# A change to a kernel

A Trainium2 kernel in Tile for eight cores. Each change is traced through the code before it is run; then its result is given, and at the end why.

## The reference

~~~python
import jax, jax.numpy as jnp
from jax import lax
import numpy as np
D_MODEL = 1024
BATCH = 1
SEQ = 1024
DEPTH = 1
HEAD_DIM = 64
FOX_HEADS = 8
DIL_GROUPS = ((128, 1), (512, 4), (2048, 16))
DIL_HEADS_PER_GROUP = 4
DIL_HEADS = DIL_HEADS_PER_GROUP * len(DIL_GROUPS)
D_FF = 4 * D_MODEL
ROPE_THETA = 500000.0
ROPE_DIM = HEAD_DIM // 4
Q_BLOCK = 128
EPS = 1e-6
NEG_INF = -1e30
FOX_W = FOX_HEADS * HEAD_DIM
DIL_W = DIL_HEADS * HEAD_DIM
DIL_OUT_W = DIL_HEADS_PER_GROUP * HEAD_DIM
IN_SPLIT_SIZES = (FOX_W, FOX_W, FOX_W, FOX_HEADS, DIL_W, DIL_W, DIL_W, D_MODEL, D_MODEL)
D_IN = sum(IN_SPLIT_SIZES)
kernel_name = 'hybrid_fox_dilated_gated_block'
def _rms_norm(x, g):
    xf = x.astype(jnp.float32)
    y = xf * lax.rsqrt(jnp.mean(xf * xf, axis=-1, keepdims=True) + EPS)
    return (y * g.astype(jnp.float32)).astype(x.dtype)
def _partial_rope(x, positions):
    half = ROPE_DIM // 2
    inv_freq = jnp.power(jnp.float32(ROPE_THETA), -jnp.arange(half, dtype=jnp.float32) * 2.0 / ROPE_DIM)
    ang = positions.astype(jnp.float32)[:, None] * inv_freq[None, :]
    cos = jnp.cos(ang)[None, :, None, :]
    sin = jnp.sin(ang)[None, :, None, :]
    xf = x.astype(jnp.float32)
    x1 = xf[..., :half]
    x2 = xf[..., half:ROPE_DIM]
    out = jnp.concatenate([x1 * cos - x2 * sin, x2 * cos + x1 * sin, xf[..., ROPE_DIM:]], axis=-1)
    return out.astype(x.dtype)
def _fox_attention(q, k, v, log_f):
    B, S, H, D = q.shape
    nb = S // Q_BLOCK
    scale = D ** -0.5
    F = jnp.cumsum(log_f, axis=1)
    F_k = jnp.transpose(F, (0, 2, 1))[:, :, None, :]
    k_pos = jnp.arange(S)
    q_blocks = jnp.swapaxes(q.reshape(B, nb, Q_BLOCK, H, D), 0, 1)
    F_blocks = jnp.swapaxes(F.reshape(B, nb, Q_BLOCK, H), 0, 1)
    def one_block(args):
        q_blk, F_blk, i = args
        s = jnp.einsum('bqhd,bkhd->bhqk', q_blk, k, preferred_element_type=jnp.float32) * scale
        s = s + jnp.transpose(F_blk, (0, 2, 1))[..., None] - F_k
        q_pos = i * Q_BLOCK + jnp.arange(Q_BLOCK)
        mask = k_pos[None, :] <= q_pos[:, None]
        s = jnp.where(mask[None, None], s, NEG_INF)
        p = jax.nn.softmax(s, axis=-1)
        return jnp.einsum('bhqk,bkhd->bqhd', p.astype(v.dtype), v)
    out = lax.map(one_block, (q_blocks, F_blocks, jnp.arange(nb)))
    return jnp.swapaxes(out, 0, 1).reshape(B, S, H, D)
def _dilated_group(q, k, v, window, dilation):
    B, S, H, D = q.shape
    L = S // dilation
    W = window // dilation
    blk = W
    Lp = -(-L // blk) * blk
    nb = Lp // blk
    N = B * dilation
    scale = D ** -0.5
    def to_sub(t):
        t = jnp.transpose(t.reshape(B, L, dilation, H, D), (0, 2, 1, 3, 4)).reshape(N, L, H, D)
        t = jnp.pad(t, ((0, 0), (0, Lp - L), (0, 0), (0, 0)))
        return t.reshape(N, nb, blk, H, D)
    def with_prev(t):
        prev = jnp.pad(t[:, :-1], ((0, 0), (1, 0), (0, 0), (0, 0), (0, 0)))
        return jnp.concatenate([prev, t], axis=2)
    qs = to_sub(q)
    k2 = with_prev(to_sub(k))
    v2 = with_prev(to_sub(v))
    s = jnp.einsum('nbqhd,nbkhd->nbhqk', qs, k2, preferred_element_type=jnp.float32) * scale
    a = jnp.arange(blk)
    kk = jnp.arange(2 * blk)
    bidx = jnp.arange(nb)
    diff = blk + a[:, None] - kk[None, :]
    key_idx = bidx[:, None] * blk - blk + kk[None, :]
    mask = ((diff >= 0) & (diff <= W))[None, :, :] & (key_idx >= 0)[:, None, :]
    s = jnp.where(mask[None, :, None], s, NEG_INF)
    m = jnp.max(s, axis=-1, keepdims=True)
    p = jnp.exp(s - m)
    denom = jnp.sum(p, axis=-1, keepdims=True)
    lse = (m + jnp.log(denom))[..., 0]
    out = jnp.einsum('nbhqk,nbkhd->nbqhd', (p / denom).astype(v.dtype), v2)
    out = out.reshape(N, Lp, H, D)[:, :L]
    out = jnp.transpose(out.reshape(B, dilation, L, H, D), (0, 2, 1, 3, 4)).reshape(B, S, H, D)
    lse = jnp.transpose(lse, (0, 1, 3, 2)).reshape(N, Lp, H)[:, :L]
    lse = jnp.transpose(lse.reshape(B, dilation, L, H), (0, 2, 1, 3)).reshape(B, S, H)
    return out, lse
def _dilated_mixture(q, k, v):
    outs, lses = [], []
    for g, (window, dilation) in enumerate(DIL_GROUPS):
        sl = slice(g * DIL_HEADS_PER_GROUP, (g + 1) * DIL_HEADS_PER_GROUP)
        o, lse = _dilated_group(q[:, :, sl], k[:, :, sl], v[:, :, sl], window, dilation)
        outs.append(o)
        lses.append(lse)
    outs = jnp.stack(outs, axis=0)
    alpha = jax.nn.softmax(jnp.stack(lses, axis=0), axis=0)
    return jnp.sum(alpha[..., None].astype(outs.dtype) * outs, axis=0)
def setup_float32(seed: int = 0) -> dict:
    key = jax.random.key(0)
    ks = jax.random.split(key, 12)
    f32 = jnp.float32
    def nrm(k, shape, fan_in):
        return jax.random.normal(k, shape, f32) * (fan_in ** -0.5)
    return {
        'x': jax.random.normal(ks[0], (BATCH, SEQ, D_MODEL), f32),
        'norm_attn_g': 1.0 + 0.02 * jax.random.normal(ks[1], (DEPTH, D_MODEL), f32),
        'w_in': nrm(ks[2], (DEPTH, D_MODEL, D_IN), D_MODEL),
        'b_forget': 2.0 + 0.5 * jax.random.normal(ks[3], (DEPTH, FOX_HEADS), f32),
        'w_branch_a': nrm(ks[4], (DEPTH, FOX_W, D_MODEL), FOX_W),
        'w_branch_b': nrm(ks[5], (DEPTH, DIL_OUT_W, D_MODEL), DIL_OUT_W),
        'w_out': nrm(ks[6], (DEPTH, D_MODEL, D_MODEL), D_MODEL),
        'norm_mlp_g': 1.0 + 0.02 * jax.random.normal(ks[7], (DEPTH, D_MODEL), f32),
        'w_up': nrm(ks[8], (DEPTH, D_MODEL, D_FF), D_MODEL),
        'w_down': nrm(ks[9], (DEPTH, D_FF, D_MODEL), D_FF),
        'norm_final_g': 1.0 + 0.02 * jax.random.normal(ks[10], (D_MODEL,), f32),
    }
def reference_float32(x, norm_attn_g, w_in, b_forget, w_branch_a, w_branch_b, w_out,
              norm_mlp_g, w_up, w_down, norm_final_g):
    B, S, _ = x.shape
    positions = jnp.arange(S)
    split_points = [int(v) for v in np.cumsum(IN_SPLIT_SIZES)[:-1]]
    for l in range(DEPTH):
        h = _rms_norm(x, norm_attn_g[l])
        proj = h @ w_in[l]
        qa, ka, va, fa, qb, kb, vb, ga, gb = jnp.split(proj, split_points, axis=-1)
        log_f = jax.nn.log_sigmoid(fa.astype(jnp.float32) + b_forget[l].astype(jnp.float32))
        oa = _fox_attention(qa.reshape(B, S, FOX_HEADS, HEAD_DIM),
                            ka.reshape(B, S, FOX_HEADS, HEAD_DIM),
                            va.reshape(B, S, FOX_HEADS, HEAD_DIM), log_f)
        qb = _partial_rope(qb.reshape(B, S, DIL_HEADS, HEAD_DIM), positions)
        kb = _partial_rope(kb.reshape(B, S, DIL_HEADS, HEAD_DIM), positions)
        ob = _dilated_mixture(qb, kb, vb.reshape(B, S, DIL_HEADS, HEAD_DIM))
        ya = oa.reshape(B, S, FOX_W) @ w_branch_a[l]
        yb = ob.reshape(B, S, DIL_OUT_W) @ w_branch_b[l]
        mixed = jax.nn.sigmoid(ga) * ya + jax.nn.sigmoid(gb) * yb
        x = x + mixed @ w_out[l]
        h = _rms_norm(x, norm_mlp_g[l])
        x = x + jnp.square(jax.nn.relu(h @ w_up[l])) @ w_down[l]
    return _rms_norm(x, norm_final_g)
_drawn_inputs = setup_float32
def setup_float32(seed=0):
    import zlib
    import numpy as np
    out = dict(_drawn_inputs(seed))
    spreads = {}
    factors = {'norm_attn_g': 6.822, 'norm_mlp_g': 8.932, 'norm_final_g': 8.483}
    for name, (base, spread) in spreads.items():
        noise = np.random.default_rng([zlib.crc32(name.encode()), seed]).standard_normal(out[name].shape)
        drawn = base * np.exp(spread * noise) if base else spread * noise
        out[name] = __import__('jax').numpy.asarray(drawn.astype(out[name].dtype))
    for name, factor in factors.items():
        out[name] = (out[name] * factor).astype(out[name].dtype)
    return out
def setup_inputs():
    return {k: jnp.asarray(v).astype(jnp.bfloat16) for k, v in setup_float32(0).items()}
def reference(**inputs):
    out = reference_float32(**{k: v.astype(jnp.float32) for k, v in inputs.items()})
    return jax.tree.map(lambda v: v.astype(jnp.bfloat16), out)
~~~

## The kernel

This version passes the check below. Parts that the changes do not touch are left out, as marked.

~~~python
import numpy as np
import concourse.bass as bass
from concourse import mybir
F32 = mybir.dt.float32
BF16 = mybir.dt.bfloat16
F16 = mybir.dt.float16
ACT = mybir.ActivationFunctionType
ALU = mybir.AluOpType
AX = mybir.AxisListType
NEG = -1.0e30
EPS = 1e-6
NW = 15
GROUPS = [list(range(8))]
def input_shard_spec():
    return {}
def _np_bf16():
    import ml_dtypes
    return ml_dtypes.bfloat16
def _tables():
    i = np.arange(128)
    tau = np.where(i < 64, 2 * i, 2 * (i - 64) + 1)
    m = np.arange(128)
    out = {}
    out["ident"] = np.eye(128)
    ok = tau[None, :] <= tau[:, None]
    out["fS"] = np.where(ok, 0, NEG)
    out["fT"] = np.where(ok.T, 0, NEG)
    d = m[:, None] - m[None, :]
    g2 = [np.where((d % 8 == 0) & (d + 128 * j >= 0), 0, NEG) for j in (3, 2, 1, 0)]
    g1 = [np.where((d % 2 == 0) & (d + 128 * j >= 0) & (d + 128 * j <= 256), 0, NEG) for j in (0, 1, 2)]
    MS, MT = [], []
    for p in range(2):
        g0 = {}
        for e in (-1, 0, 1):
            diff = (2 * m + p)[:, None] - (128 * e + tau)[None, :]
            g0[e] = np.where((diff >= 0) & (diff <= 128), 0, NEG)
        blocks = g2 + [g0[0], g0[1], g1[0], g1[1], g0[-1], g1[2]]
        MS.append(np.concatenate(blocks, 1))
        MT.append(np.concatenate([b.T for b in blocks], 1))
    out["MS"] = np.stack(MS)
    out["MT"] = np.stack(MT)
    inv = np.power(np.float32(500000.0), -np.arange(8, dtype=np.float32) * 2.0 / 16)
    def cs(t):
        a = (t.astype(np.float32)[..., None] * inv).astype(np.float32)
        c, s_ = np.cos(a), np.sin(a)
        return np.concatenate([c, c, s_, s_], -1).astype(np.float32)
    ropeA = cs(128 * np.arange(8)[None, :] + tau[:, None]).reshape(128, 256)
    ropeB = np.stack([cs(2 * (128 * np.arange(4)[None, :] + m[:, None]) + p).reshape(128, 128) for p in range(2)])
    tri = (tau[:, None] <= tau[None, :]).astype(np.float32)
    return out, np.concatenate([tri, np.ones((128, 128), np.float32), ropeA], 1), ropeB
def kernel(tc, ins, outs):
    nc = tc.nc
    x = ins["x"]
    w_in = ins["w_in"][0].rearrange("(k p) c -> p k c", p=128)
    wa_d = ins["w_branch_a"][0].rearrange("(k p) c -> p k c", p=128)
    wb_d = ins["w_branch_b"][0].rearrange("(k p) c -> p k c", p=128)
    wo_d = ins["w_out"][0].rearrange("(k p) c -> p k c", p=128)
    wu_d = ins["w_up"][0].rearrange("(k p) c -> p k c", p=128)
    wd_d = ins["w_down"][0].rearrange("(k p) c -> p k c", p=128)
    out = outs[0]
    bf = _np_bf16()
    tabs, tri_np, ropeB_np = _tables()
    inl = {k: nc.inline_tensor(np.ascontiguousarray(v.astype(bf)), name="tb_" + k) for k, v in tabs.items()}
    qk_np = np.zeros((64, 5632), np.float16)
    qk_np[1:4, 0:1024] = 64.0
    qk_np[0, 2048:4096] = 64.0
    inl_qk = nc.inline_tensor(qk_np, name="tb_qk")
    inl_tri = nc.inline_tensor(np.ascontiguousarray(tri_np.astype(np.float32)), name="tb_tri")
    inl_rb = nc.inline_tensor(np.ascontiguousarray(ropeB_np), name="tb_ropeb")
    from contextlib import ExitStack
    st = ExitStack()
    with st:
        cst = st.enter_context(tc.sbuf_pool(name="cst", bufs=1))
        wk = st.enter_context(tc.sbuf_pool(name="wk", bufs=1))
        w8 = st.enter_context(tc.sbuf_pool(name="w8", bufs=NW))
        ps = st.enter_context(tc.psum_pool(name="ps", bufs=2))
        BUFS = {"s": 3, "t": 2, "v": 1, "m": 1, "g": 1}
        def P(tag, name, shape=(128, 512), dt=F32):
            return ps.tile(list(shape), dt, name=name, tag=tag, bufs=BUFS[tag])
        def slot(name, shape, dt=BF16):
            return w8.tile(list(shape), dt, name=name, tag="w")
        ld = nc.sync.dma_start
        st.enter_context(tc.manual_schedule())
        chain = []
        def after(ins, name):
            tc.add_manual_dep(ins.ins, name, mybir.DependencyInfo(mybir.DependencyClass.Sync, mybir.DependencyReason.DATA),
                              reason="pace")
        def bulk(out_, in_, gate=None):
            n = out_.shape[1] // 2
            for h in range(2):
                d = ld(out=out_[:, h * n:(h + 1) * n, :], in_=in_[:, h * n:(h + 1) * n, :])
                if len(chain) >= 2:
                    after(d, chain[-2].ins.name)
                if gate is not None:
                    after(d, gate.ins.name)
                chain.append(d)
        xt = []
        def load_x(R, n=1):
            xv = x[0, R * 128:(R + n) * 128, :].rearrange("(r i w) d -> w i r d", w=2, i=64)
            for w in range(2):
                (nc.scalar.dma_start if w and R == 0 else ld)(out=xs_[R // 4][w * 64:(w + 1) * 64, R % 4:R % 4 + n, :], in_=xv[w])
            for q in range(R, R + n):
                xt.append(xs_[q // 4][:, q % 4, :])
        nc.scalar.preload_act_table_set("natural_log_exp_and_others")
        wz = wk.tile([128, 512], BF16, name="wz")
        nc.vector.memset(wz[:], 0.0)
        for i in range(8):
            pz = P("t", "pz")
            nc.tensor.matmul(pz[:], wz[:, 0:128], wz[:], start=True, stop=True)
        xs_ = [slot("xA", [128, 4, 1024]), slot("xB", [128, 4, 1024])]
        load_x(0)
        ident = cst.tile([128, 128], BF16, name="ident")
        ld(out=ident[:], in_=inl["ident"][:, :])
        g1v = cst.tile([128, 8], BF16, name="g1v")
        ld(out=g1v[:], in_=ins["norm_attn_g"][0].rearrange("(k p) -> p k", p=128))
        load_x(1)
        load_x(2, 2)
        pid = nc.sync.partition_id()
        par = pid % 2
        hj = pid // 2
        f64 = pid * 64
        j64 = hj * 64
        QB, KB, VB = 1544, 2312, 3080
        GA = 3848
        WA = slot("WA", [128, 8, 336])
        WB = slot("WB", [128, 8, 448])
        def lw(t, c, off, n=64):
            ld(out=t[:, :, c:c + n], in_=w_in[:, :, bass.ds(off, n)], allow_slow_non_contiguous=True)
        lw(WA, 0, j64 + VB)
        lw(WA, 64, f64 + 1024)
        lw(WA, 128, j64 + KB)
        lw(WA, 192, pid + 1536, 1)
        bfor = cst.tile([128, 1], BF16, name="bfor")
        ld(out=bfor[:], in_=ins["b_forget"][0:1, bass.ds(pid, 1)].to_broadcast([128, 1]))
        load_x(4, 2)
        load_x(6, 2)
        lw(WA, 208, f64)
        lw(WA, 272, f64 + 512)
        hTa = slot("hTa", [128, 4, 1024], F16)
        hTb = slot("hTb", [128, 4, 1024], F16)
        hown = slot("hown", [128, 8, 512], F16)
        def hk(k):
            return (hTa if k < 4 else hTb)[:, k % 4, :]
        idh = cst.tile([128, 128], F16, name="idh")
        nhalf = cst.tile([128, 1], F32, name="nhalf")
        epsv = cst.tile([128, 1], F32, name="epsv")
        nc.vector.memset(nhalf[:], -0.5)
        nc.vector.memset(epsv[:], EPS)
        nc.vector.tensor_copy(idh[:], ident[:])
        QK = cst.tile([128, 5632], F16, name="QK")
        qf, kf, k0 = QK[:, 0:1024], QK[:, 1024:2048], QK[:, 2048:3072]
        k1, k2 = QK[:, 3072:3584], QK[:, 3584:4096]
        qD = QK[:, 4096:5632].rearrange("p (g c) -> p g c", g=3)
        aA = cst.tile([128, 8, 216], F16, name="aA")
        aB = cst.tile([128, 4, 450], F16, name="aB")
        F4 = cst.tile([128, 8, 4], F16, name="F4")
        xrA = wk.tile([128, 8, 65], F32, name="xrA")
        xrB = wk.tile([128, 4, 5, 16], F32, name="xrB")
        zf = wk.tile([128, 8], F32, name="zf")
        one8 = wk.tile([128, 8], F32, name="one8")
        G = nc.gpsimd
        def memsets():
            G.memset(aA[:].rearrange("p r (a c) -> p r a c", a=3)[:, :, 0:2, 64:65], 1.0)
            G.memset(aB[:, :, 384:385], 1.0)
            G.memset(aB[:, :, 449:450], 1.0)
            G.memset(F4[:, :, 0:1], 64.0)
            G.memset(one8[:], 1.0)
        wd = []
        def load_wd(i, gate=None):
            n_, c = i // 4, i % 4
            t = slot("wd%d" % i, [128, 8, 512])
            bulk(t[:], wd_d[:, c * 8:(c + 1) * 8, n_ * 512:(n_ + 1) * 512], gate)
            wd.append(t)
        dgs = {}
        def stats(R):
            ss = wk.tile([128, 1], F32, name="ss", tag="ss", bufs=4)
            junk = wk.tile([128, 1024], BF16, name="junk", tag="junk", bufs=2)
            nc.scalar.activation(junk[:], xt[R], ACT.Square, accum_out=ss[:])
            rr = wk.tile([128, 1], F32, name="rs", tag="rs", bufs=4)
            if R < 2:
                nc.scalar.activation(rr[:], ss[:], ACT.Ln, bias=epsv[:], scale=1.0 / 1024)
                nc.scalar.activation(rr[:], rr[:], ACT.Exp, scale=-0.5)
            else:
                G.tensor_scalar(ss[:], ss[:], 1.0 / 1024, EPS, ALU.mult, ALU.add)
                G.tensor_tensor(rr[:], ss[:], nhalf[:], ALU.pow)
            dgs[R] = rr
        def diag(R):
            dg = wk.tile([128, 128], F16, name="dg", tag="dg", bufs=4)
            nc.vector.tensor_scalar(dg[:], ident[:], dgs[R][:], None, ALU.mult)
            dgs[R] = dg
        def flip(R):
            t, dg = xt[R], dgs[R]
            pa, pb = P("s", "pxa", (128, 4, 128)), P("s", "pxb", (128, 4, 128))
            for k in range(8):
                nc.tensor.matmul((pa if k < 4 else pb)[:, k % 4, :], t[:, k * 128:(k + 1) * 128], dg[:], start=True, stop=True)
            cols = slice(R * 128, (R + 1) * 128)
            nc.vector.tensor_tensor(hTa[:, :, cols], pa[:], g1v[:, 0:4].unsqueeze(2).to_broadcast([128, 4, 128]), ALU.mult)
            nc.vector.tensor_tensor(hTb[:, :, cols], pb[:], g1v[:, 4:8].unsqueeze(2).to_broadcast([128, 4, 128]), ALU.mult)
        def owncopy(R):
            G.tensor_copy(hown[:, 0:4, R * 64:(R + 1) * 64], hTa[:, :, bass.ds(pv * 64 + R * 128, 64)])
            G.tensor_copy(hown[:, 4:8, R * 64:(R + 1) * 64], hTb[:, :, bass.ds(pv * 64 + R * 128, 64)])
        def projA(R):
            pA = P("t", "pA")
            for k in range(8):
                nc.tensor.matmul(pA[:, 0:193], hk(k)[:, R * 128:(R + 1) * 128], WA[:, k, 0:193], start=(k == 0), stop=(k == 7))
            nc.scalar.copy(aA[:, R, :].rearrange("p (a c) -> p a c", a=3)[:, :, 0:64], pA[:, 0:192].rearrange("p (a c) -> p a c", a=3))
            nc.scalar.copy(xrA[:, R, :], pA[:, 128:193])
        def projQK(h):
            pq = P("s", "pq")
            for k in range(8):
                nc.tensor.matmul(pq[:], WA[:, k, 208:336], hk(k)[:, h * 512:(h + 1) * 512], start=(k == 0), stop=(k == 7))
            nc.scalar.mul(qf[0:64, h * 512:(h + 1) * 512], pq[0:64, :], 0.125)
            nc.vector.tensor_copy(kf[0:64, h * 512:(h + 1) * 512], pq[64:128, :])
        for i, o_ in enumerate((QB, QB + 256, QB + 512, KB + 256, KB + 512, VB + 256, VB + 512)):
            lw(WB, i * 64, j64 + o_)
        pv = nc.gpsimd.partition_id() % 2
        ld(out=QK[64:128, :], in_=inl_qk[:, :])
        rB = cst.tile([128, 4, 32], F32, name="rB")
        ld(out=rB[:].rearrange("p a b -> p (a b)"), in_=inl_rb[bass.ds(par, 1), :, :].rearrange("o p c -> (o p) c"))
        tri = cst.tile([128, 512], F32, name="tri")
        ld(out=tri[:], in_=inl_tri[:, :])
        def rope(xr, cos, sin, o1, o2, shp, nm, lo, hi):
            A_ = wk.tile(shp, F32, name="rpA" + nm)
            B_ = wk.tile(shp, F32, name="rpB" + nm)
            G.tensor_tensor(A_[:], xr, cos, ALU.mult)
            G.tensor_tensor(B_[:], xr, sin, ALU.mult)
            G.tensor_tensor(o1, lo(A_), hi(B_), ALU.subtract)
            G.tensor_tensor(o2, hi(A_), lo(B_), ALU.add)
        def projB(b):
            pB = [None]
            def part(k0_, k1_):
                if k0_ == 0:
                    pB[0] = P("s", "pB")
                for k in range(k0_, k1_):
                    nc.tensor.matmul(pB[0][:, 0:448], hown[:, k, b * 128:(b + 1) * 128], WB[:, k, :], start=(k == 0), stop=(k == 7))
                if k1_ == 8:
                    nc.scalar.copy(aB[:, b, 0:384], pB[0][:, 0:384])
                    nc.scalar.copy(aB[:, b, 385:449], pB[0][:, 384:448])
                    nc.scalar.copy(xrB[:, b], pB[0][:, 0:320].rearrange("p (h d) -> p h d", d=64)[:, :, 0:16])
                    qk = aB[:, b, 0:320].rearrange("p (h d) -> p h d", d=64)
                    rope(xrB[:, b], rB[:, b, 0:16].unsqueeze(1).to_broadcast([128, 5, 16]),
                         rB[:, b, 16:32].unsqueeze(1).to_broadcast([128, 5, 16]),
                         qk[:, :, 0:8], qk[:, :, 8:16], [128, 5, 16], "b", lambda t: t[:, :, 0:8], lambda t: t[:, :, 8:16])
            return [lambda: part(0, 4), lambda: part(4, 8)]
        fillB = [projB(b) for b in range(4)]
        for R in range(4):
            stats(R)
            if R == 1:
                memsets()
        diag(0)
        diag(1)
        flip(0)
        diag(2)
        flip(1)
        for R in range(7):
            if R + 3 < 8:
                diag(R + 3)
            if R + 2 < 8:
                flip(R + 2)
            projA(R)
            if R + 4 < 8:
                stats(R + 4)
            owncopy(R)
            if R == 5:
                projQK(0)
        owncopy(7)
        fS = cst.tile([128, 128], BF16, name="fS")
        fT = cst.tile([128, 128], BF16, name="fT")
        ld(out=fS[:], in_=inl["fS"][:, :])
        ld(out=fT[:], in_=inl["fT"][:, :])
        MS = cst.tile([128, 1280], BF16, name="MS")
        MT = cst.tile([128, 1280], BF16, name="MT")
        ld(out=MS[:], in_=inl["MS"][bass.ds(par, 1), :, :].rearrange("o p c -> (o p) c"))
        ld(out=MT[:], in_=inl["MT"][bass.ds(par, 1), :, :].rearrange("o p c -> (o p) c"))
        wgb = slot("wgb", [128, 4096])
        wg = wgb[:, 0:2048].rearrange("p (k c) -> p k c", c=256)
        wb = wgb[:, 2048:4096].rearrange("p (k c) -> p k c", c=1024)
        for i in range(2):
            ld(out=wg[:, :, i * 128:(i + 1) * 128], in_=w_in[:, :, bass.ds(pid * 128 + (GA + i * 1024), 128)])
        xo = cst.tile([128, 1024], BF16, name="xo")
        xv = x[0, bass.ds(pid * 128, 128), :].rearrange("(i w) d -> w i d", w=2)
        for w in range(2):
            ld(out=xo[w * 64:(w + 1) * 64, :], in_=xv[w])
        wa = slot("wa", [128, 4, 1024])
        bulk(wa[:], wa_d)
        bulk(wb, wb_d)
        wo = []
        for n_ in range(2):
            t = slot("wo%d" % n_, [128, 8, 512])
            bulk(t[:], wo_d[:, :, n_ * 512:(n_ + 1) * 512])
            wo.append(t)
        g2v = cst.tile([128, 8], BF16, name="g2v")
        ld(out=g2v[:], in_=ins["norm_mlp_g"][0].rearrange("(k p) -> p k", p=128))
        gfv = cst.tile([128, 1024], BF16, name="gfv")
        ld(out=gfv[:], in_=ins["norm_final_g"][:].unsqueeze(0).to_broadcast([128, 1024]))
        wu = []
        def load_wu(c, gate=None):
            t = slot("wu%d" % c, [128, 8, 512])
            bulk(t[:], wu_d[:, :, c * 512:(c + 1) * 512], gate)
            wu.append(t)
        for c in range(4):
            load_wu(c)
        projA(7)
        rA = tri[:, 256:512].rearrange("p (r c) -> p r c", c=32)
        rope(xrA[:, :, 0:16], rA[:, :, 0:16], rA[:, :, 16:32], aA[:, :, 144:152], aA[:, :, 152:160], [128, 8, 16], "a",
             lambda t: t[:, :, 0:8], lambda t: t[:, :, 8:16])
        az = wk.tile([128, 8], F32, name="az")
        nc.vector.tensor_scalar(zf[:].unsqueeze(2), xrA[:, :, 64:65], bfor[:], None, ALU.add)
        nc.vector.tensor_scalar(az[:], zf[:], -1.0, None, ALU.mult)
        nc.vector.tensor_tensor(az[:], az[:], zf[:], ALU.min)
        nc.scalar.activation(az[:], az[:], ACT.Exp)
        nc.scalar.activation(az[:], az[:], ACT.Ln, bias=1.0)
        nc.scalar.preload_act_table_set("exp_and_others")
        lf = wk.tile([128, 8], F32, name="lf")
        nc.vector.scalar_tensor_tensor(lf[:], zf[:], 0.0, az[:], ALU.min, ALU.subtract)
        cs = wk.tile([128, 8], F32, name="cs")
        nc.vector.tensor_tensor_scan(cs[:], one8[:], lf[:], 0.0, ALU.mult, ALU.add)
        nc.vector.tensor_tensor(cs[:], cs[:], lf[:], ALU.subtract)
        projQK(1)
        load_wu(4)
        load_wu(5)
        pF = P("m", "pF")
        nc.tensor.matmul(pF[:, 0:8], tri[:, 0:128], lf[:], start=True, stop=False)
        nc.tensor.matmul(pF[:, 0:8], tri[:, 128:256], cs[:], start=False, stop=True)
        nF = wk.tile([128, 8], F32, name="nF")
        nc.vector.tensor_scalar(nF[:], pF[:, 0:8], -1.0 / 64, None, ALU.mult)
        for i in range(3):
            nc.vector.tensor_copy(F4[:, :, 1 + i], nF[:])
            if i < 2:
                nc.vector.tensor_tensor(nF[:], nF[:], F4[:, :, 1 + i], ALU.subtract)
        for f in fillB[0]:
            f()
        fill = fillB[1] + fillB[2] + fillB[3]
        gS = cst.tile([128, 8, 256], F16, name="gS")
        def gates(a, h):
            pg = [None]
            def part(k0_, k1_):
                if k0_ == 0:
                    pg[0] = P("s" if a == 0 else "g", "pg")
                for k in range(k0_, k1_):
                    nc.tensor.matmul(pg[0][:], wg[:, k, a * 128:(a + 1) * 128], hk(k)[:, h * 512:(h + 1) * 512], start=(k == 0), stop=(k == 7))
                if k1_ == 8:
                    nc.scalar.activation(gS[:, h * 4:h * 4 + 4, a * 128:(a + 1) * 128], pg[0][:].rearrange("p (s t) -> p s t", s=4), ACT.Tanh, scale=0.5)
            return [lambda: part(0, 4), lambda: part(4, 8)]
        for a in range(2):
            for h in range(2):
                fill += gates(a, h)
        def run_fill(n):
            for _ in range(min(n, len(fill))):
                fill.pop(0)()
        for h in range(2):
            pr = P("t", "pr")
            for b in range(4):
                nc.tensor.matmul(pr[64:68, b * 128:(b + 1) * 128], F4[:, h * 4 + b, :], idh[:], start=True, stop=True)
            (nc.scalar.copy if h else nc.vector.tensor_copy)(kf[64:68, h * 512:(h + 1) * 512], pr[64:68, :])
        def trK0():
            pt0 = P("v", "pt0", (128, 1024), F16)
            for R in range(8):
                nc.tensor.transpose(pt0[0:64, R * 128:(R + 1) * 128], aA[:, R, 144:208], idh[:])
            nc.scalar.copy(k0[0:64, :], pt0[0:64, :])
        def trB1():
            pt1 = P("v", "pt1", (128, 1024), F16)
            pt3 = P("m", "pt3", (128, 1024), F16)
            for b in range(4):
                nc.tensor.transpose(pt1[:, b * 128:(b + 1) * 128], aB[:, b, 0:128], idh[:])
                nc.tensor.transpose(pt3[:, b * 128:(b + 1) * 128], aB[:, b, 128:256], idh[:])
            nc.scalar.mul(qD[0:64, 0, :], pt1[0:64, 0:512], 0.125)
            nc.scalar.mul(qD[0:64, 1, :], pt1[64:128, 0:512], 0.125)
            nc.vector.tensor_scalar(qD[0:64, 2, :], pt3[0:64, 0:512], 0.125, None, ALU.mult)
            nc.vector.tensor_copy(k1[0:64, :], pt3[64:128, 0:512])
        def trB2():
            pt2 = P("v", "pt2", (128, 1024), F16)
            for b in range(4):
                nc.tensor.transpose(pt2[0:64, b * 128:(b + 1) * 128], aB[:, b, 256:320], idh[:])
            nc.vector.tensor_copy(k2[0:64, :], pt2[0:64, 0:512])
        po_cur = {}
        oF = cst.tile([64, 1024], BF16, name="oF")
        oD = cst.tile([64, 512], BF16, name="oD")
        def put_mrow(mx, q_ap, ncol):
            negm = wk.tile([128, 1], F16, name="negm", tag="negm", bufs=4)
            if ncol == 1:
                nc.vector.tensor_scalar(negm[:], mx[:, 0:1], -1.0 / 64, None, ALU.mult)
            elif ncol == 2:
                nc.vector.tensor_scalar(negm[:], mx[:, 0:1], mx[:, 1:2], -1.0 / 64, ALU.max, ALU.mult)
            else:
                nc.vector.tensor_scalar(mx[:, 0:1], mx[:, 0:1], mx[:, 1:2], None, ALU.max)
                nc.vector.tensor_scalar(negm[:], mx[:, 0:1], mx[:, 2:3], -1.0 / 64, ALU.max, ALU.mult)
            return negm
        class Fox:
            def __init__(self, b):
                self.b = b
            def s(self):
                b = self.b
                n = 128 * (b + 1)
                mx = wk.tile([128, 4], F32, name="mx", tag="mx", bufs=4)
                nb_ = 0
                for c0 in range(0, n, 512):
                    w_ = min(512, n - c0)
                    t = P("s", "sf")
                    last = c0 + w_ == n
                    nc.tensor.matmul(t[:, 0:w_], qf[:, b * 128:(b + 1) * 128], kf[:, c0:c0 + w_], start=True, stop=not last)
                    if last:
                        nc.tensor.matmul(t[:, w_ - 128:w_], ident[:], fS[:], start=False, stop=True)
                    nc.vector.reduce_max(mx[:, nb_:nb_ + 1], t[:, 0:w_], axis=AX.X)
                    nb_ += 1
                self.negm = put_mrow(mx, None, nb_)
            def m(self):
                pm = P("m", "pm")
                nc.tensor.matmul(pm[64:65, 0:128], self.negm[:], idh[:], start=True, stop=True)
                nc.scalar.copy(qf[64:65, self.b * 128:(self.b + 1) * 128], pm[64:65, 0:128])
            def t(self):
                b = self.b
                self.p = []
                for c0 in range(0, b + 1, 4):
# ... lines 415 to 421 left out
                    pT = wk.tile([128, 512], BF16, name="pT", tag="pT", bufs=8)
                    nc.scalar.activation(pT[:, 0:(e - c0) * 128], t[:, 0:(e - c0) * 128], ACT.Exp)
                    self.p.append(pT)
            def v(self):
                b = self.b
                po = P("v", "poF", (128, 65))
                for kt in range(b + 1):
                    nc.tensor.matmul(po[:], self.p[kt // 4][:, (kt % 4) * 128:(kt % 4 + 1) * 128], aA[:, kt, 72:137],
                                     start=(kt == 0), stop=(kt == b))
                fin_o(po, otF, b)
        otF = wk.tile([128, 8, 64], BF16, name="otF")
        otD = wk.tile([128, 4, 64], BF16, name="otD")
        def fin_o(po, ot, b):
            rc = wk.tile([128, 1], F32, name="rc1", tag="rc1", bufs=4)
            nc.vector.reciprocal(rc[:], po[:, 64:65])
            nc.vector.tensor_scalar(ot[:, b, :], po[:, 0:64], rc[:], None, ALU.mult)
        def flip_o(ot, dst, b0, b1):
            pt = P("s", "pto", (128, 1024), BF16)
            for b in range(b0, b1):
                nc.tensor.transpose(pt[0:64, (b - b0) * 128:(b - b0 + 1) * 128], ot[:, b, :], ident[:])
            nc.vector.tensor_copy(dst[:, b0 * 128:b1 * 128], pt[0:64, 0:(b1 - b0) * 128])
        class Dil:
# ... lines 444 to 455 left out
            def chunks(self):
                for c0 in range(0, len(self.it), 4):
                    yield c0, self.it[c0:c0 + 4]
            def s(self):
                b = self.b
                mx = wk.tile([128, 4], F32, name="mx", tag="mx", bufs=4)
                nb_ = 0
                for c0, its in self.chunks():
                    t = P("s", "sd")
                    w_ = 128 * len(its)
                    for i, (kk, ko, g, vv) in enumerate(its):
                        nc.tensor.matmul(t[:, i * 128:(i + 1) * 128], qD[:, g, b * 128:(b + 1) * 128], kk[:, ko:ko + 128], start=True, stop=True)
                    jk = wk.tile([128, 512], BF16, name="jk", tag="junk", bufs=2)
                    nc.vector.tensor_tensor_reduce(jk[:, 0:w_], t[:, 0:w_], MS[:, self.m0 + c0 * 128:self.m0 + c0 * 128 + w_], 1.0, -3.0e38,
                                                   ALU.add, ALU.max, accum_out=mx[:, nb_:nb_ + 1])
                    nb_ += 1
                self.negm = put_mrow(mx, None, nb_)
            def m(self):
                pm = P("m", "pmD")
                nc.tensor.matmul(pm[64:65, 0:128], self.negm[:], idh[:], start=True, stop=True)
                nc.scalar.copy(qD[64:65, :, self.b * 128:(self.b + 1) * 128], pm[64:65, 0:128].unsqueeze(1).to_broadcast([1, 3, 128]))
            def t(self):
                b = self.b
                self.p = []
                for c0, its in self.chunks():
# ... lines 481 to 487 left out
                    pT = wk.tile([128, 512], BF16, name="pT", tag="pT", bufs=8)
                    nc.scalar.activation(pT[:, 0:w_], t[:, 0:w_], ACT.Exp)
                    self.p.append(pT)
            def v(self):
                b = self.b
                po = P("v", "poD", (128, 65))
                n = len(self.it)
                for i, (kk, ko, g, vv) in enumerate(self.it):
                    nc.tensor.matmul(po[:], self.p[i // 4][:, (i % 4) * 128:(i % 4 + 1) * 128], vv, start=(i == 0), stop=(i == n - 1))
                fin_o(po, otD, b)
        def a2a(dst, src):
            with tc.collective(replica_groups=GROUPS, shared_outs=[dst], sems=1) as cc:
                (recv,) = cc.sems
                cc.remote_dma_broadcast_einops(dst, src, remote_sem=recv, rearrange="R p S f -> S p R f")
                cc.wait_inc(recv, 16, acquire=[dst])
        gR = cst.tile([128, 8, 256], F16, name="gR")
        rF = cst.tile([64, 8, 128], BF16, name="rF")
        rD = cst.tile([64, 8, 64], BF16, name="rD")
        pkF = wk.tile([128, 4, 128], BF16, name="pkF")
        def pack_f():
            rFv = rF[:].rearrange("p (i a) f -> p i a f", a=2)
            nc.vector.tensor_copy(pkF[64:128], rFv[:, :, 1])
            nc.vector.tensor_copy(pkF[0:64], rFv[:, :, 0])
        items = [Fox(b) for b in range(8)] + [Dil(b) for b in (3, 2, 1, 0)]
        N_ = len(items)
        ys = []
        def ya_part(h):
            t = P("s", "ya", (128, 4, 128))
            for r in range(4):
                c = (h * 4 + r) * 128
                for k in range(4):
                    nc.tensor.matmul(t[:, r, :], wa[:, k, c:c + 128], pkF[:, k, :], start=(k == 0), stop=(k == 3))
            ys.append(t)
        id2 = cst.tile([128, 128], BF16, name="id2")
        G.tensor_scalar(id2[:], ident[:], 2.0, None, ALU.mult)
        pos = []
        def seeds():
            for h in range(2):
                t = P("t", "pw", (128, 4, 128))
                for r in range(4):
                    c = (h * 4 + r) * 128
                    nc.tensor.matmul(t[:, r, :], xo[:, c:c + 128], id2[:], start=(r == 0), stop=False)
                pos.append(t)
        pre = {4: trK0, 5: trB1, 6: trB2, 7: lambda: flip_o(otF, oF, 0, 4), 10: lambda: flip_o(otF, oF, 4, 8),
               13: lambda: flip_o(otD, oD, 1, 4)}
        for i in range(N_ + 2):
# ... lines 534 to 536 left out
                items[i].s()
            if i in pre:
                pre[i]()
            run_fill(2 if i < 4 else 1)
            if i == 12:
                pack_f()
                ya_part(0)
            if 2 <= i:
                items[i - 2].v()
# ... lines 546 to 549 left out
            if i == 11:
                run_fill(99)
                a2a(gR[:], gS[:])
        flip_o(otD, oD, 0, 1)
# ... lines 554 to 556 left out
        m1 = wk.tile([128, 8, 128], BF16, name="m1", tag="xt", bufs=3)
        m2 = wk.tile([128, 8, 128], BF16, name="m2", tag="xt", bufs=3)
        mixT = wk.tile([128, 8, 128], BF16, name="mixT", tag="xt", bufs=3)
        pkD = wk.tile([128, 2, 128], BF16, name="pkD")
        rDv = rD[:].rearrange("p (i a w) f -> p i a w f", a=2, w=2)
        pkDv = pkD[:].rearrange("p i (w f) -> p i w f", w=2)
        def gate(dst, h, a, t):
            hs = slice(h * 4, h * 4 + 4)
            nc.vector.scalar_tensor_tensor(dst[:, hs], gR[:, hs, a * 128:(a + 1) * 128], 1.0, t[:], ALU.add, ALU.mult)
# ... lines 566 to 589 left out
        x1g = wk.tile([128, 8, 128], BF16, name="x1g", tag="xt", bufs=3)
        x1h = wk.tile([128, 8, 128], F16, name="x1h", tag="xt", bufs=3)
        g2h = cst.tile([128, 8], F32, name="g2h")
# ... lines 593 to 600 left out
        x1t = wk.tile([128, 1024], F32, name="x1t", tag="f4", bufs=2)
        ss2 = wk.tile([128, 1], F32, name="ss2")
        r2 = wk.tile([128, 1], F32, name="r2")
        pus = {}
        def up(c, k0_, k1_):
            if k0_ == 0:
                pus[c] = P("s", "pu", (128, 4, 128))
            for f in range(4):
                for k in range(k0_, k1_):
                    nc.tensor.matmul(pus[c][:, f, :], wu[c][:, k, f * 128:(f + 1) * 128], x1g[:, k, :], start=(f == 0 and k == 0), stop=(f == 3 and k == 7))
        up(0, 0, 4)
        up(1, 0, 4)
        for c in range(8):
            up(c, 4 if c < 2 else 0, 8)
            pu = pus[c]
            ur = wk.tile([128, 4, 128], F32, name="ur", tag="rc", bufs=2)
            nc.scalar.activation(ur[:], pu[:], ACT.Relu)
            nc.vector.tensor_tensor(uT[:, c * 4:c * 4 + 4, :], ur[:], ur[:], ALU.mult)
            if c == 1:
# ... lines 620 to 624 left out
                junk = wk.tile([128, 1024], BF16, name="junk", tag="junk", bufs=2)
# ... lines 626 to 630 left out
        rall = cst.tile([128, 8, 1], F32, name="rall")
        ss3 = wk.tile([128, 3], F32, name="ss3")
        r3 = wk.tile([128, 1], F32, name="r3")
        sd = wk.tile([128, 1024], BF16, name="sd", tag="xt", bufs=3)
        x2 = wk.tile([128, 1024], F32, name="x2", tag="f4", bufs=2)
# ... lines 636 to 639 left out
        with tc.collective(replica_groups=GROUPS, shared_outs=[ally0[:], ally1[:], rall[:]], sems=4) as cc:
            sems = cc.sems
            for j, (c0, w_) in enumerate(pieces):
# ... lines 643 to 647 left out
                junk = wk.tile([128, 1024], BF16, name="junk", tag="junk", bufs=2)
# ... lines 649 to 658 left out
            for j in range(3):
                cc.wait_inc(sems[j], 16, acquire=[dsts[j]])
            cc.wait_inc(sems[3], 16, acquire=[rall[:]])
        ov = out[0].rearrange("(s i w) d -> w i s d", i=64, w=2)
        ys = [slot("y0", [128, 4, 1024]), slot("y1", [128, 4, 1024])]
        done = 0
        for R in range(8):
# ... lines 666 to 675 left out
~~~

## The check

Each version is built for the chip and then run in the instruction-level simulator with its race detector on. The run must end, and the outputs must be finite and agree with the reference within bounds. A version can fail by a data race, a semaphore race, a deadlock, NaN or inf, wrong values, a read of memory that it has not written, or a refusal by the build. The simulator fills memory that was never written with NaN and refuses most reads of bytes that still belong to an earlier tile. Tile gives a tile its slot at its first write; tiles of one tag take their slots in the order in which the code first writes them, while other ready work may be reordered; a deadlock over slots is found when the kernel is built.

## Change 1, to the kernel above

~~~diff
--- before.py
+++ after.py
@@ -12,7 +12,7 @@
 NW = 15
 GROUPS = [list(range(8))]
 def input_shard_spec():
-    return {}
+    return {"x": (None, ("core_a", "core_b", "hbm"), None)}
 def _np_bf16():
     import ml_dtypes
     return ml_dtypes.bfloat16
@@ -61,10 +61,6 @@
     bf = _np_bf16()
     tabs, tri_np, ropeB_np = _tables()
     inl = {k: nc.inline_tensor(np.ascontiguousarray(v.astype(bf)), name="tb_" + k) for k, v in tabs.items()}
-    qk_np = np.zeros((64, 5632), np.float16)
-    qk_np[1:4, 0:1024] = 64.0
-    qk_np[0, 2048:4096] = 64.0
-    inl_qk = nc.inline_tensor(qk_np, name="tb_qk")
     inl_tri = nc.inline_tensor(np.ascontiguousarray(tri_np.astype(np.float32)), name="tb_tri")
     inl_rb = nc.inline_tensor(np.ascontiguousarray(ropeB_np), name="tb_ropeb")
     from contextlib import ExitStack
@@ -94,27 +90,20 @@
                 if gate is not None:
                     after(d, gate.ins.name)
                 chain.append(d)
-        xt = []
-        def load_x(R, n=1):
-            xv = x[0, R * 128:(R + n) * 128, :].rearrange("(r i w) d -> w i r d", w=2, i=64)
-            for w in range(2):
-                (nc.scalar.dma_start if w and R == 0 else ld)(out=xs_[R // 4][w * 64:(w + 1) * 64, R % 4:R % 4 + n, :], in_=xv[w])
-            for q in range(R, R + n):
-                xt.append(xs_[q // 4][:, q % 4, :])
         nc.scalar.preload_act_table_set("natural_log_exp_and_others")
         wz = wk.tile([128, 512], BF16, name="wz")
         nc.vector.memset(wz[:], 0.0)
         for i in range(8):
             pz = P("t", "pz")
             nc.tensor.matmul(pz[:], wz[:, 0:128], wz[:], start=True, stop=True)
-        xs_ = [slot("xA", [128, 4, 1024]), slot("xB", [128, 4, 1024])]
-        load_x(0)
+        xo = cst.tile([128, 1024], BF16, name="xo")
+        xv = x[0].rearrange("(i w) d -> w i d", w=2)
+        ld(out=xo[0:64, :], in_=xv[0])
+        nc.scalar.dma_start(out=xo[64:128, :], in_=xv[1])
         ident = cst.tile([128, 128], BF16, name="ident")
         ld(out=ident[:], in_=inl["ident"][:, :])
         g1v = cst.tile([128, 8], BF16, name="g1v")
-        ld(out=g1v[:], in_=ins["norm_attn_g"][0].rearrange("(k p) -> p k", p=128))
-        load_x(1)
-        load_x(2, 2)
+        nc.gpsimd.dma_start(out=g1v[:], in_=ins["norm_attn_g"][0].rearrange("(k p) -> p k", p=128))
         pid = nc.sync.partition_id()
         par = pid % 2
         hj = pid // 2
@@ -132,15 +121,14 @@
         lw(WA, 192, pid + 1536, 1)
         bfor = cst.tile([128, 1], BF16, name="bfor")
         ld(out=bfor[:], in_=ins["b_forget"][0:1, bass.ds(pid, 1)].to_broadcast([128, 1]))
-        load_x(4, 2)
-        load_x(6, 2)
         lw(WA, 208, f64)
         lw(WA, 272, f64 + 512)
-        hTa = slot("hTa", [128, 4, 1024], F16)
-        hTb = slot("hTb", [128, 4, 1024], F16)
+        hTa = slot("hTa", [128, 4096], F16)
+        hTb = slot("hTb", [128, 4096], F16)
         hown = slot("hown", [128, 8, 512], F16)
-        def hk(k):
-            return (hTa if k < 4 else hTb)[:, k % 4, :]
+        HC = [t[:, i * 2048:(i + 1) * 2048].rearrange("p (r f) -> p r f", r=8) for t in (hTa, hTb) for i in range(2)]
+        def hk(k, r0, r1):
+            return HC[k // 2][:, r0:r1, (k % 2) * 128:(k % 2 + 1) * 128]
         idh = cst.tile([128, 128], F16, name="idh")
         nhalf = cst.tile([128, 1], F32, name="nhalf")
         epsv = cst.tile([128, 1], F32, name="epsv")
@@ -171,50 +159,75 @@
             t = slot("wd%d" % i, [128, 8, 512])
             bulk(t[:], wd_d[:, c * 8:(c + 1) * 8, n_ * 512:(n_ + 1) * 512], gate)
             wd.append(t)
-        dgs = {}
-        def stats(R):
-            ss = wk.tile([128, 1], F32, name="ss", tag="ss", bufs=4)
-            junk = wk.tile([128, 1024], BF16, name="junk", tag="junk", bufs=2)
-            nc.scalar.activation(junk[:], xt[R], ACT.Square, accum_out=ss[:])
-            rr = wk.tile([128, 1], F32, name="rs", tag="rs", bufs=4)
-            if R < 2:
-                nc.scalar.activation(rr[:], ss[:], ACT.Ln, bias=epsv[:], scale=1.0 / 1024)
-                nc.scalar.activation(rr[:], rr[:], ACT.Exp, scale=-0.5)
-            else:
-                G.tensor_scalar(ss[:], ss[:], 1.0 / 1024, EPS, ALU.mult, ALU.add)
-                G.tensor_tensor(rr[:], ss[:], nhalf[:], ALU.pow)
-            dgs[R] = rr
-        def diag(R):
-            dg = wk.tile([128, 128], F16, name="dg", tag="dg", bufs=4)
-            nc.vector.tensor_scalar(dg[:], ident[:], dgs[R][:], None, ALU.mult)
-            dgs[R] = dg
-        def flip(R):
-            t, dg = xt[R], dgs[R]
-            pa, pb = P("s", "pxa", (128, 4, 128)), P("s", "pxb", (128, 4, 128))
-            for k in range(8):
-                nc.tensor.matmul((pa if k < 4 else pb)[:, k % 4, :], t[:, k * 128:(k + 1) * 128], dg[:], start=True, stop=True)
-            cols = slice(R * 128, (R + 1) * 128)
-            nc.vector.tensor_tensor(hTa[:, :, cols], pa[:], g1v[:, 0:4].unsqueeze(2).to_broadcast([128, 4, 128]), ALU.mult)
-            nc.vector.tensor_tensor(hTb[:, :, cols], pb[:], g1v[:, 4:8].unsqueeze(2).to_broadcast([128, 4, 128]), ALU.mult)
-        def owncopy(R):
-            G.tensor_copy(hown[:, 0:4, R * 64:(R + 1) * 64], hTa[:, :, bass.ds(pv * 64 + R * 128, 64)])
-            G.tensor_copy(hown[:, 4:8, R * 64:(R + 1) * 64], hTb[:, :, bass.ds(pv * 64 + R * 128, 64)])
-        def projA(R):
-            pA = P("t", "pA")
-            for k in range(8):
-                nc.tensor.matmul(pA[:, 0:193], hk(k)[:, R * 128:(R + 1) * 128], WA[:, k, 0:193], start=(k == 0), stop=(k == 7))
-            nc.scalar.copy(aA[:, R, :].rearrange("p (a c) -> p a c", a=3)[:, :, 0:64], pA[:, 0:192].rearrange("p (a c) -> p a c", a=3))
-            nc.scalar.copy(xrA[:, R, :], pA[:, 128:193])
-        def projQK(h):
-            pq = P("s", "pq")
-            for k in range(8):
-                nc.tensor.matmul(pq[:], WA[:, k, 208:336], hk(k)[:, h * 512:(h + 1) * 512], start=(k == 0), stop=(k == 7))
-            nc.scalar.mul(qf[0:64, h * 512:(h + 1) * 512], pq[0:64, :], 0.125)
-            nc.vector.tensor_copy(kf[0:64, h * 512:(h + 1) * 512], pq[64:128, :])
+        sq = wk.tile([128, 2], F32, name="sq")
+        rs1 = wk.tile([128, 1], F32, name="rs1")
+        junk = wk.tile([128, 1024], BF16, name="junk", tag="junk", bufs=2)
+        jk0 = wk.tile([128, 1024], BF16, name="jk0", tag="junk", bufs=2)
+        nc.scalar.activation(junk[:, 0:512], xo[:, 0:512], ACT.Square, accum_out=sq[:, 0:1])
+        nc.vector.tensor_tensor_reduce(jk0[:, 0:512], xo[:, 512:1024], xo[:, 512:1024], 1.0, 0.0, ALU.mult, ALU.add, accum_out=sq[:, 1:2])
+        nc.vector.tensor_scalar(sq[:, 1:2], sq[:, 1:2], 1.0 / 1024, EPS, ALU.mult, ALU.add)
+        nc.scalar.activation(rs1[:], sq[:, 0:1], ACT.Ln, bias=sq[:, 1:2], scale=1.0 / 1024)
+        nc.scalar.activation(rs1[:], rs1[:], ACT.Exp, scale=-0.5)
+        g1f = cst.tile([128, 8], F32, name="g1f")
+        nc.vector.tensor_copy(g1f[:], g1v[:])
+        dg = wk.tile([128, 128], F16, name="dg")
+        nc.vector.tensor_scalar(dg[:], ident[:], rs1[:], None, ALU.mult)
+        hs_ = wk.tile([128, 8, 128], F16, name="hsend")
+        px = [P("s", "px", (128, 4, 128)) for _ in range(2)]
+        for k in (0, 1, 4, 5, 2, 3, 6, 7):
+            nc.tensor.matmul(px[k // 4][:, k % 4, :], xo[:, k * 128:(k + 1) * 128], dg[:], start=True, stop=True)
+        for c in (0, 1):
+            nc.vector.tensor_tensor(hs_[:, 2 * c:2 * c + 2, :], px[0][:, 2 * c:2 * c + 2, :],
+                                    g1f[:, 2 * c:2 * c + 2].unsqueeze(2).to_broadcast([128, 2, 128]), ALU.mult)
+        for k in range(4, 8):
+            nc.scalar.activation(hs_[:, k, :], px[1][:, k % 4, :], ACT.Copy, scale=g1f[:, k:k + 1])
+        pAs = [P(t, "pA", (128, 2, 193)) for t in ("s", "t", "v", "m")]
+        pqs = [P(t, "pq", (128, 4, 128)) for t in ("t", "g")]
+        def evacA(j):
+            cp = nc.scalar.copy if j % 2 == 0 else nc.vector.tensor_copy
+            R = slice(2 * j, 2 * j + 2)
+            cp(xrA[:, R, :], pAs[j][:, :, 128:193])
+            cp(aA[:, R, :].rearrange("p r (a c) -> p r a c", a=3)[:, :, :, 0:64], pAs[j][:, :, 0:192].rearrange("p r (a c) -> p r a c", a=3))
+        def chunk(c):
+            first = None
+            for R in range(8):
+                for k in (2 * c, 2 * c + 1):
+                    i_ = nc.tensor.matmul(pAs[R // 2][:, R % 2, :], hk(k, R, R + 1)[:, 0, :], WA[:, k, 0:193],
+                                          start=(k == 0 and R % 2 == 0), stop=(k == 7 and R % 2 == 1))
+                    first = first or i_
+                if c == 3 and R % 2 == 1:
+                    evacA(R // 2)
+            for h in range(2):
+                for k in (2 * c, 2 * c + 1):
+                    nc.tensor.matmul(pqs[h][:], WA[:, k, 208:336], hk(k, 4 * h, 4 * h + 4), start=(k == 0), stop=(k == 7))
+            return first
+        def evacQK(h):
+            q_ = pqs[h][:].rearrange("p r t -> p (r t)")
+            nc.scalar.mul(qf[0:64, h * 512:(h + 1) * 512], q_[0:64, :], 0.125)
+            nc.vector.tensor_copy(kf[0:64, h * 512:(h + 1) * 512], q_[64:128, :])
+        pv = nc.gpsimd.partition_id() % 2
+        with tc.collective(replica_groups=GROUPS, shared_outs=[hTa[:], hTb[:]], sems=4) as cc:
+            sems = cc.sems
+            for c in range(4):
+                cc.remote_dma_broadcast_einops(HC[c], hs_[:, 2 * c:2 * c + 2, :].rearrange("p k t -> p (k t)"), remote_sem=sems[c],
+                                               repeat="R p f -> S p R f")
+            G.memset(QK[64:128, :], 0.0)
+            G.memset(QK[64:68, 0:1024], 64.0)
+            G.memset(QK[64:65, 2048:4096], 64.0)
+            memsets()
+            for c in range(4):
+                cc.wait_inc(sems[c], 16, acquire=[HC[c]])
+                G.tensor_copy(hown[:, 2 * c:2 * c + 2, :].rearrange("p k (r i) -> p r k i", i=64),
+                              HC[c].rearrange("p r (k t) -> p r k t", k=2)[:, :, :, bass.ds(pv * 64, 64)])
+                f_ = chunk(c)
+                if c == 1:
+                    gateWB = f_
+        for h in range(2):
+            evacQK(h)
         for i, o_ in enumerate((QB, QB + 256, QB + 512, KB + 256, KB + 512, VB + 256, VB + 512)):
-            lw(WB, i * 64, j64 + o_)
-        pv = nc.gpsimd.partition_id() % 2
-        ld(out=QK[64:128, :], in_=inl_qk[:, :])
+            d = ld(out=WB[:, :, i * 64:(i + 1) * 64], in_=w_in[:, :, bass.ds(j64 + o_, 64)], allow_slow_non_contiguous=True)
+            if i == 0:
+                after(d, gateWB.ins.name)
         rB = cst.tile([128, 4, 32], F32, name="rB")
         ld(out=rB[:].rearrange("p a b -> p (a b)"), in_=inl_rb[bass.ds(par, 1), :, :].rearrange("o p c -> (o p) c"))
         tri = cst.tile([128, 512], F32, name="tri")
@@ -243,27 +256,6 @@
                          qk[:, :, 0:8], qk[:, :, 8:16], [128, 5, 16], "b", lambda t: t[:, :, 0:8], lambda t: t[:, :, 8:16])
             return [lambda: part(0, 4), lambda: part(4, 8)]
         fillB = [projB(b) for b in range(4)]
-        for R in range(4):
-            stats(R)
-            if R == 1:
-                memsets()
-        diag(0)
-        diag(1)
-        flip(0)
-        diag(2)
-        flip(1)
-        for R in range(7):
-            if R + 3 < 8:
-                diag(R + 3)
-            if R + 2 < 8:
-                flip(R + 2)
-            projA(R)
-            if R + 4 < 8:
-                stats(R + 4)
-            owncopy(R)
-            if R == 5:
-                projQK(0)
-        owncopy(7)
         fS = cst.tile([128, 128], BF16, name="fS")
         fT = cst.tile([128, 128], BF16, name="fT")
         ld(out=fS[:], in_=inl["fS"][:, :])
@@ -277,10 +269,6 @@
         wb = wgb[:, 2048:4096].rearrange("p (k c) -> p k c", c=1024)
         for i in range(2):
             ld(out=wg[:, :, i * 128:(i + 1) * 128], in_=w_in[:, :, bass.ds(pid * 128 + (GA + i * 1024), 128)])
-        xo = cst.tile([128, 1024], BF16, name="xo")
-        xv = x[0, bass.ds(pid * 128, 128), :].rearrange("(i w) d -> w i d", w=2)
-        for w in range(2):
-            ld(out=xo[w * 64:(w + 1) * 64, :], in_=xv[w])
         wa = slot("wa", [128, 4, 1024])
         bulk(wa[:], wa_d)
         bulk(wb, wb_d)
@@ -300,7 +288,8 @@
             wu.append(t)
         for c in range(4):
             load_wu(c)
-        projA(7)
+        load_wu(4)
+        load_wu(5)
         rA = tri[:, 256:512].rearrange("p (r c) -> p r c", c=32)
         rope(xrA[:, :, 0:16], rA[:, :, 0:16], rA[:, :, 16:32], aA[:, :, 144:152], aA[:, :, 152:160], [128, 8, 16], "a",
              lambda t: t[:, :, 0:8], lambda t: t[:, :, 8:16])
@@ -316,9 +305,7 @@
         cs = wk.tile([128, 8], F32, name="cs")
         nc.vector.tensor_tensor_scan(cs[:], one8[:], lf[:], 0.0, ALU.mult, ALU.add)
         nc.vector.tensor_tensor(cs[:], cs[:], lf[:], ALU.subtract)
-        projQK(1)
-        load_wu(4)
-        load_wu(5)
+        fillB[0][0]()
         pF = P("m", "pF")
         nc.tensor.matmul(pF[:, 0:8], tri[:, 0:128], lf[:], start=True, stop=False)
         nc.tensor.matmul(pF[:, 0:8], tri[:, 128:256], cs[:], start=False, stop=True)
@@ -328,9 +315,9 @@
             nc.vector.tensor_copy(F4[:, :, 1 + i], nF[:])
             if i < 2:
                 nc.vector.tensor_tensor(nF[:], nF[:], F4[:, :, 1 + i], ALU.subtract)
-        for f in fillB[0]:
-            f()
-        fill = fillB[1] + fillB[2] + fillB[3]
+        fillB[0][1]()
+        fillB[1][0]()
+        fill = [fillB[1][1]] + fillB[2] + fillB[3]
         gS = cst.tile([128, 8, 256], F16, name="gS")
         def gates(a, h):
             pg = [None]
@@ -338,7 +325,7 @@
                 if k0_ == 0:
                     pg[0] = P("s" if a == 0 else "g", "pg")
                 for k in range(k0_, k1_):
-                    nc.tensor.matmul(pg[0][:], wg[:, k, a * 128:(a + 1) * 128], hk(k)[:, h * 512:(h + 1) * 512], start=(k == 0), stop=(k == 7))
+                    nc.tensor.matmul(pg[0][:].rearrange("p (s t) -> p s t", s=4), wg[:, k, a * 128:(a + 1) * 128], hk(k, 4 * h, 4 * h + 4), start=(k == 0), stop=(k == 7))
                 if k1_ == 8:
                     nc.scalar.activation(gS[:, h * 4:h * 4 + 4, a * 128:(a + 1) * 128], pg[0][:].rearrange("p (s t) -> p s t", s=4), ACT.Tanh, scale=0.5)
             return [lambda: part(0, 4), lambda: part(4, 8)]
@@ -537,9 +524,10 @@
                 items[i].s()
             if i in pre:
                 pre[i]()
-            run_fill(2 if i < 4 else 1)
+            run_fill(2 if i == 0 else 1)
+            if i == 11:
+                pack_f()
             if i == 12:
-                pack_f()
                 ya_part(0)
             if 2 <= i:
                 items[i - 2].v()
~~~

### Trace

1. Diff inventory, in order.
   - `input_shard_spec` shards `x`, so `x[0]` should be 128 rows per core.
   - The `inl_qk` table and its load into `QK[64:128, :]` go.
   - `load_x`, `xA` and `xB` go (tag "w"). `xo` is loaded early, and `g1v` moves to the gpsimd queue.
   - `hTa`/`hTb` become [128, 4096], viewed as four `HC` chunks [128, 8, 256].
   - `stats`, `diag`, `flip`, `owncopy`, `projA` and `projQK` are replaced by one local norm, `px` (tag s), `hs_`, `pAs` (s, t, v, m), `pqs` (t, g), and a four-semaphore broadcast collective. Three memsets on `QK` replace the table.
   - WB loads follow `gateWB`. `load_wu(4)` and `load_wu(5)` move up.
   - The fill order and `run_fill` counts change. `gates` uses the new `hk`. `pack_f` moves to i = 11.

2. Input and norm. `xv = x[0].rearrange("(i w) d -> w i d", w=2)` gives two [64, 1024] views, filling partitions 0-63 and 64-127 of `xo`: even tokens first, which is the `tau` order. ScalarE sums squares of columns 0-511 into `sq[:, 0:1]`. VectorE sums 512-1023 into `sq[:, 1:2]`, then maps it to s2/1024 + EPS. The Ln has scale 1/1024 and takes that as bias, so it sees (s1+s2)/1024 + EPS; Exp at -0.5 gives the rms factor. Both accumulators are F32. Whether shard order equals `partition_id` order is not shown by the printed lines.

3. Slots of tag "w". First writers are now WA, hTa, hTb, hown, WB, wgb, wa, wo0, wo1 and wu0 to wu5: 9 + 6 = 15 = `NW`. Loading wu4 and wu5 early therefore needs no release. The largest shape is still 4096 two-byte elements.

4. `px` and `hs_`. Two s banks of [128, 4, 128] F32 are 2048 bytes each. All eight k in (0, 1, 4, 5, 2, 3, 6, 7) are written once, each with start=True, with no accumulation across k. A later start in the same bank clears bits, not data, so finished blocks survive. VectorE evacuates k 0-3 and ScalarE k 4-7; all eight rows of `hs_` are written before their broadcasts read them.

5. Do the groups in `pAs` destroy each other? Each bank holds two R of 193 columns, 386·4 = 1544 bytes. In chunk 0, bank 0: R=0, k=0 has start=True and clears the bank; R=0, k=1 adds; R=1, k=0 has start=False and meets clear bits, so it overwrites; R=1, k=1 adds. This is the first idiom of the Trainium skill's PSUM page: one clearing matmul per bank, later groups on disjoint columns. Chunks 1 and 2 only add. In chunk 3, `evacA(R // 2)` follows the last matmul of its bank. `pqs` spans 512 columns and clears only at k=0. Bank use is px, px, pA in s, pA and pq in t, and one each in v, m and g, which fits 3+2+1+1+1.

6. Collective. Each core sends `hs_` chunk c to slot R of `HC[c]` on all peers, and `cc.wait_inc(sems[c], 16, acquire=[HC[c]])` precedes the hown copy and `chunk(c)`. There is one semaphore per chunk, so no increment of another chunk can satisfy a wait. The hown copy takes 64 of 128 tokens per block at `pv * 64`, in order (r, i), as `owncopy` did. `gateWB` is a chunk-1 matmul and depends on no WB load, so that dependency forms no cycle.

7. `QK` rows 64-127. The removed table set row 0 (partition 64) of columns 0-1023 to zero: `qk_np[1:4, 0:1024] = 64.0` begins at row 1. The new lines are `G.memset(QK[64:128, :], 0.0)`, then `G.memset(QK[64:68, 0:1024], 64.0)`, which includes partition 64. So `qf[64, :]` starts at 64 instead of 0. The k row `QK[64:65, 2048:4096]` is 64 as before, and the qD region stays 0. Does anything clear `qf[64]` before it is read? `evacQK` writes only `qf[0:64]`. The only printed later writer is `Fox.m`, `nc.scalar.copy(qf[64:65, ...], pm[64:65, 0:128])`, which runs after `Fox.s` of the same b because it needs `self.negm`.

8. Effect in `Fox.s`. `kf[64:68]` comes from F4 transposed: row 64 is 64.0 (`G.memset(F4[:, :, 0:1], 64.0)`), and rows 65-67 are the three pieces of -F/64. The score matmul contracts all 128 partitions of `qf` and `kf`. The row-64 term was 0·64 and is now 64·64 = 4096, added to every column of every query. With true row maximum M, `reduce_max` returns M + 4096, and `put_mrow` gives about -(M + 4096)/64, near -64, representable in F16.

9. Following it to the exponential. `Fox.m` replaces `qf[64]` by that negm, so the +4096 is gone when the transposed scores are made. Row 64 then contributes 64·negm = -(M + 4096), and each score becomes s - M - 4096. The matmul lines of `Fox.t` are left out; the printed `ACT.Exp` has no bias or scale, so the subtraction has to come through this row. F16 rounding of negm moves the value by a few units at most. exp(-4096) is 0 in fp32, so every pT is 0.
   In `v`, `po[:, 64]` sums zeros against the ones column and gives 0. `nc.vector.reciprocal(rc[:], po[:, 64:65])` gives inf, and `po[:, 0:64] * rc` is 0·inf = NaN. b = 0, 4 and 7 behave alike, since all of columns 0-1023 were set. `otF` goes through `flip_o`, `pkF` and `ya_part` towards the output.
   Dil is unaffected: its qD row starts at 0.

10. Fill order against s slots. i=0 pops B1 second half and B2 first half; i=1 to 3 pop B2 second, B3 first and B3 second, before `trB1` at i=5 reads aB. Gates a0h1 open at i=6 and close at i=7, after Fox(7)'s two sf tiles and `flip_o`'s pto. Would pto lack a bank? The two sf tiles end at their `reduce_max`, ahead of pto in program order, so one of three banks can come free while the gate tile stays open. A strict rotation would differ, but slots are given at first write from free ones.

11. `pack_f` at i=11 reads `rF`. Its exchange is in left-out lines; `oF` is complete at pre[10], so an exchange at i=10 would precede it.

12. Weighing. The slot question (step 10) and the `rF` placement (step 11) are only possible faults. Step 7 is deterministic: partition 64 of the Fox queries starts at 64, shifting the maximum by 4096, which the exponential pass then subtracts from unshifted scores. The softmax denominator becomes zero and its reciprocal inf. Forecast: the kernel builds and runs up to the first Fox normalisation, then shows inf and NaN.

Verdict before the run: it produces NaN or inf (chance of passing: 4 in 100).

### Result

The version produced NaN or inf.

~~~text
concourse.bass_interp.WorkerFailure: Worker process crashed during simulation: 1 (exit code 1), 2 (exit code 1), 3 (exit code 1), 4 (exit code 1), 5 (exit code 1), 6 (exit code 1), 7 (exit code 1), 8 (exit code 1)
Worker 1 raised bass_rust.NonfiniteError: rc1_515 has 128 nonfinite elements, 100%
(The other workers' errors are in this exception's `raised`, and on stderr.)
~~~

## Trying a fix

Step 7 found this fault. The message's rc1_515, nonfinite in 128 elements, 100%, is `rc[:]` of `fin_o`, a reciprocal of zero denominators in every row. The repair restores zero on `QK[64:65, 0:1024]` and leaves 64 on partitions 65 to 67.

~~~diff
--- before.py
+++ after.py
@@ -214,4 +214,5 @@
             G.memset(QK[64:128, :], 0.0)
             G.memset(QK[64:68, 0:1024], 64.0)
+            G.memset(QK[64:65, 0:1024], 0.0)
             G.memset(QK[64:65, 2048:4096], 64.0)
             memsets()
~~~

The row maximum loses its 4096 offset, so each softmax denominator is at least near one. The added memset starts at partition 64, as its neighbours do, and Tile orders the overlapping writes; no slot or semaphore is added. Whether the shard of `x` follows `partition_id`, and `pack_f` at i = 11, could still fail behind the NaN. A pass is likely. Chance of passing: 85 in 100.

The patched version passed the check.

The run confirms the repair for the simulator; the patched version was not run on a chip. The patch cures the fault: row 64 of the Fox queries again starts at zero, and the later copy in `Fox.m` still fills it. It gives up no part of the change and costs one more memset on GpSimd. The doubts named in the forecast did not show.

## Why change 1 failed

The deciding rule comes from the code: the row that will hold minus the maximum must be zero while the maximum is taken. The removed table kept it, because `qk_np[1:4, 0:1024] = 64.0` began at its row 1 and left its row 0 at zero in those columns.

On a chip the result is harmed too (not run): the same arithmetic leaves a zero denominator, and 0·inf is NaN. The checker only reports what the numbers already are.

The trace in hindsight. Steps 7 to 9 decided it, and they hold. Step 9 rested on left-out lines of `Fox.t` for the transposed scores; the message and the passing run fit its account.

The patched version keeps the fill order and the `pack_f` position and passes, so the doubts of steps 10 and 11 are settled for the build and simulator. It likewise leaves the shard order of step 2 unchanged and passes, which settles that doubt for the checked values. None of these was a second fault.

To carry over. When memsets replace a constant table, compare every row and column range of the table with them, including rows that must start at zero because a later step fills them.
